# A change to a kernel

A Trainium2 kernel in raw Bass. Each change is traced through the code before it is run; then its result is given, and at the end why.

## The inputs

From the reference program:

~~~python
D_MODEL = 1024
BATCH = 1
SEQ = 256
DEPTH = 1
DEC_BATCH = 8
DEC_SEQ = 8
PAST_LEN = 2048
PAGE_SIZE = 128
D_MIX = D_MODEL
CONV_W = D_MIX // 2
CONV_GROUPS = 8
CONV_K = 3
LRU_W = D_MIX - CONV_W
LRU_HEADS = 8
LRU_HEAD_DIM = LRU_W // LRU_HEADS
LRU_CONV_K = 4
LRU_C = 8.0
N_EXPERTS = 32
TOP_K = 4
D_FF = D_MODEL
SWIGLU_LIMIT = 7.0
SWIGLU_ALPHA = 1.702
MOE_BLOCK = 128
LN_EPS = 1e-5
RMS_EPS = 1e-6
DEEPNORM_ALPHA = (2.0 * DEPTH) ** 0.25
DEEPNORM_BETA = (8.0 * DEPTH) ** -0.25
IN_COLS = 3 * CONV_W + 2 * LRU_W
kernel_name = "hybrid_conv_rglru_moe_decoder_step"
~~~

The reference program's inputs, by name, type and shape:

~~~text
x_prompt: float32 [1, 256, 1024]
x_sample: float32 [8, 8, 1024]
state_conv_a: float32 [1, 8, 2, 512]
state_conv_b: float32 [1, 8, 3, 512]
state_lru_h: float32 [1, 8, 512]
w_in: float32 [1, 1024, 2560]
conv_a_w: float32 [1, 3, 512]
conv_b_w: float32 [1, 4, 512]
conv_b_b: float32 [1, 512]
lru_wa: float32 [1, 8, 64, 64]
lru_ba: float32 [1, 512]
lru_wi: float32 [1, 8, 64, 64]
lru_bi: float32 [1, 512]
lru_lambda: float32 [1, 512]
gn_a: float32 [1, 512]
gn_b: float32 [1, 512]
w_out: float32 [1, 1024, 1024]
ln1_g: float32 [1, 1024]
ln1_b: float32 [1, 1024]
router_w: float32 [1, 1024, 32]
router_b: float32 [1, 32]
exp_w_gate: float32 [1, 32, 1024, 1024]
exp_b_gate: float32 [1, 32, 1024]
exp_w_up: float32 [1, 32, 1024, 1024]
exp_b_up: float32 [1, 32, 1024]
exp_w_down: float32 [1, 32, 1024, 1024]
exp_b_down: float32 [1, 32, 1024]
ln2_g: float32 [1, 1024]
ln2_b: float32 [1, 1024]
~~~

## The kernel

This version passes the check below. Parts that the changes do not touch are left out, as marked.

~~~python
import math
from contextlib import ExitStack
import concourse.bass as bass
from concourse import mybir
P = 128
D = 1024
CH = D // P
SEQ = 256
NB, DS = 8, 8
T = SEQ + NB * DS
TILES = [(0, 128), (128, 128), (256, 64)]
CW = 512
# ... lines 13 to 18 left out
NE, TOPK = 32, 4
UT = 64
MAXU = NE + T * TOPK // UT
TABW = MAXU + 2
HALF = D // 2
SLOTW = 4 * D
NSLOT = 6
# ... lines 26 to 28 left out
BELOW, TAKEN = -3e38, 3e38
X1_SHARES = (1, 2, 1)
# ... lines 31 to 33 left out
ROW_SA, ROW_SB, ROW_H0, ROW_LG, ROW_LB, ROWS = 13, 29, 53, 61, 63, 65
CHAN = 68
OUT_PA, OUT_PB, OUT_PH, OUT_SA, OUT_SB, OUT_SH, OUTS = 0, 2, 5, 6, 22, 46, 54
# ... lines 37 to 50 stand in the diff
    ALU, ACT, AX = mybir.AluOpType, mybir.ActivationFunctionType, mybir.AxisListType
    with ExitStack() as ctx:
        def sb(name, shape, dt=fp32):
            return ctx.enter_context(nc.sbuf_tensor(name, shape, dt))
        def sem(name):
            return ctx.enter_context(nc.semaphore(name))
        ring = sb("ring", [P, NSLOT, SLOTW])
        late_pad = sb("late_pad", [P, SLOTW])
        x = late_pad[:, 0:3 * D].rearrange("p (t n) -> p t n", n=D)
        ln_g = late_pad[:, 3 * D:4 * D]
        xT = sb("xT", [P, CH, T])
        ident = sb("ident", [P, P])
        ones = sb("ones", [P, P])
# ... lines 64 to 68 left out
        member = sb("member", [P, 3, UT], bf16)
# ... lines 70 to 76 left out
        iota_e = sb("iota_e", [P, NE])
        unit_base = sb("unit_base", [P, TABW])
        unit_steps = sb("unit_steps", [P, T // UT - 1])
        iota_s = sb("iota_s", [P, UT])
        part_1 = sb("part_1", [P, 1])
        router_w = sb("router_w", [P, CH, NE])
        router_b = sb("router_b", [P, NE])
        ln_b = sb("ln_b", [P, D])
        stats = sb("stats", [P, 3, 12])
        mean_var = sb("mean_var", [P, 3, 2])
        rstd = sb("rstd", [P, 3])
        shift = sb("shift", [P, 3])
        unit_expert = sb("unit_expert", [1, TABW], i32)
        units_through = sb("units_through", [1, NE], i32)
        last_unit = sb("last_unit", [1, 1], i32)
        AREA = 4 * SLOTW
        area = sb("area", [P, AREA])
        at = [0]
        def carve(parts, *dims):
            n = math.prod(dims)
            v = area[0:parts, at[0]:at[0] + n]
            at[0] += n
            assert at[0] <= AREA, at[0]
            return v if len(dims) == 1 else v.rearrange("p (a b) -> p a b", b=dims[1])
# ... lines 101 to 105 left out
        mult = carve(P, CT, OW)
# ... lines 107 to 118 left out
        sq_sum = carve(P, 2, T)
        mixT = sb("mixT", [P, CH, T])
        rms = sb("rms", [P, 6])[:, :]
# ... lines 122 to 129 stand in the diff
        gates_T = ln_b[:, HALF + HALF // 2:HALF + HALF // 2 + P + UT]
        down_bias = ln_b[:, 0:HALF]
        y_least = ln_b[:, HALF:HALF + HALF // 2].bitcast(bf16)
# ... lines 133 to 139 stand in the diff
        gsum = carve(P, 6)
# ... lines 141 to 151 stand in the diff
        expert_col = carve(P, 1)
        first_place = carve(P, 3)
        gate_rest = carve(P, 3, NE)
# ... lines 155 to 160 left out
        x_parts = [xT_flat[:, k * HALF:(k + 1) * HALF].bitcast(bf16) for k in range(5)] + \
            [mixT_flat[:, k * HALF:(k + 1) * HALF].bitcast(bf16) for k in range(3)]
        x_rows = mixT_flat[:, 3 * HALF:4 * HALF]
        xTu = mixT_flat[:, 4 * HALF:5 * HALF]
# ... lines 165 to 170 stand in the diff
            "params_in gatew_in router_in ln1_in ln2_in "
            "ident_ok four_ok consts_ok pads_ok bd_zero hist_ok "
# ... lines 173 to 185 left out
        slot_loaded = [sem(f"slot_loaded{i}") for i in range(NSLOT)]
        pad_loaded = [sem(f"pad_loaded{i}") for i in range(NSLOT)]
        x_in, x1_ok, ln2_ok = ([sem(f"{n}{t}") for t in range(3)] for n in ("x_in", "x1_ok", "ln2_ok"))
        arrived = [sem(f"arrived{c}") for c in range(CH)]
        piece_in = {3: {0: arrived[0], 3: arrived[1]}, 5: {0: arrived[2], 3: arrived[3]}}
        half_used = [sem(f"half_used{m}") for m in range(3)]
# ... lines 192 to 197 left out
        def slot_src(s, e):
            m = experts[s // 2]
            rows = m[e, (s % 2) * HALF:(s % 2 + 1) * HALF, :] if isinstance(e, int) else \
# ... lines 201 to 209 stand in the diff
        def sample_cols(v_, j):
            w_ = v_[:, j, S0:OW]
            return bass.AP(tensor=w_.tensor, offset=w_.offset, ap=[w_.ap[0], (SEG, NB), (1, DS)])
        @block.sync
        def _(sp):
            for t, (t0, n) in enumerate(TILES):
                src = a["x_prompt"][0, t0:t0 + n, :] if t < 2 else a["x_sample"].rearrange("b s d -> (b s) d")
                sp.dma_start(x[0:n, t, :], src).then_inc(x_in[t], 16)
            for i, (g, s) in enumerate(IN_GROUPS[:3]):
                group = ring[:, s, :].rearrange("p (c n) -> p c n", n=CW)
                if i == 0:
                    for c in range(CH):
                        sp.dma_start(group[:, c, :], w_in_v[:, c, g * CW:(g + 1) * CW])\
                            .then_inc(arrived[c] if c < CH - 1 else slot_loaded[s], 16)
# ... lines 224 to 226 left out
                sp.dma_start(group, w_in_v[:, :, g * CW:(g + 1) * CW]).then_inc(slot_loaded[s], 16)
# ... lines 228 to 236 left out
            for s in range(3):
                sp.dma_start(ring[:, s, :], slot_src(s, 0)).then_inc(slot_loaded[s], 16)
# ... lines 239 to 245 left out
            for i, (g, s) in enumerate(IN_GROUPS[3:]):
                sp.wait_ge(S["proj_done"], CT * (i + 1))
                sp.dma_start(ring[:, s, :].rearrange("p (c n) -> p c n", n=CW),
                             w_in_v[:, :, g * CW:(g + 1) * CW]).then_inc(slot_loaded[s], 16)
            sp.wait_ge(S["proj_done"], 3 * CT)
            sp.dma_start(slot(5), w_out_v[:, CT:CH, :]).then_inc(slot_loaded[5], 16)
            sp.wait_ge(S["proj_done"], 4 * CT)
            sp.dma_start(slot(3), w_out_v[:, 0:CT, :]).then_inc(slot_loaded[3], 16)
            sp.wait_ge(S["proj_done"], 5 * CT)
# ... lines 255 to 264 stand in the diff
            sp.wait_ge(S["states_sb"], 1)
            for name, col, n in (("prompt_conv_a", OUT_PA, 2), ("prompt_conv_b", OUT_PB, 3),
# ... lines 267 to 269 left out
                dst = a[name][0]
                if "conv" in name:
                    dst = dst.rearrange("b k c -> (b k) c")
                sp.dma_start(dst, states_out[col:col + n, :]).then_inc(S["states_dma"], 16)
            for t in range(3):
                sp.wait_ge(x1_ok[t], X1_SHARES[t])
            for g in range(4):
# ... lines 277 to 302 stand in the diff
                if s not in piece_in:
                    sp.dma_start(ring[:, s, :], slot_src(s, NE - 1)).then_inc(slot_loaded[s], 16)
# ... lines 305 to 308 left out
            sp.wait_ge(slot_loaded[4], 16 * (NE - 1 + PRIOR[4]))
# ... lines 310 to 316 left out
            for s in piece_in:
                for piece in piece_in[s].values():
                    sp.wait_ge(piece, 32)
                sp.sem_inc(slot_loaded[s], 16)
            for t, (t0, n) in enumerate(TILES):
                for h_ in range(2):
                    cols = slice(h_ * HALF, (h_ + 1) * HALF)
                    sp.wait_ge(ln2_ok[t], h_ + 1 if t < 2 else 1)
                    dst = a["y_prompt"][0, t0:t0 + n, cols] if t < 2 else \
                        a["y_sample"].rearrange("b s d -> (b s) d")[:, cols]
                    src = result[:, t, cols] if t < 2 else result[UT * h_:UT * h_ + UT, 2, 0:HALF]
                    sp.dma_start(dst, src).then_inc(S["out_dma"], 16)
# ... lines 329 to 331 left out
        def _(pool):
            g = nc.gpsimd
            step = [0]
            def settle(ins):
                step[0] += 1
                ins.then_inc(S["pool_step"], 1)
                pool.wait_ge(S["pool_step"], step[0])
# ... lines 339 to 387 left out
            for j in range(CT):
                last = put_samples(j, OUT_SA, 2, cv_pad[:, j, samples], SEG - 2)
# ... lines 390 to 427 stand in the diff
                    cols = slice(h_ * HALF, (h_ + 1) * HALF)
                    pool.wait_ge(S["ln2_scaled"], 2 * t + h_ + 1)
                    g.tensor_tensor(result[:, t, cols], result[:, t, cols], ln2_b[:, cols], ALU.add)\
                        .then_inc(ln2_ok[t], 1)
        @block.scalar
        def _(act):
            s_ = nc.scalar
            step = [0]
            def settle(ins):
                step[0] += 1
                ins.then_inc(S["act_step"], 1)
                act.wait_ge(S["act_step"], step[0])
# ... lines 440 to 511 left out
            def states_copied():
                act.wait_ge(S["states_psum"], 1)
                s_.copy(states_out, bank[2][0:OUTS, :]).then_inc(S["states_sb"], 1)
# ... lines 515 to 519 left out
            def logit_parts(t):
                n = TILES[t][1]
                act.wait_ge(S["part_psum"], NORM_ORDER.index(t) + 1)
                s_.copy(logit_part[:, t, 0:n], bank[LOGIT_BANKS[t]][:, 0:n]).then_inc(S["part_ok"], 1)
            def root(t):
                n = TILES[t][1]
                act.wait_ge(S["var_ok"], NORM_ORDER.index(t) + 1)
                s_.activation(rstd[0:n, t:t + 1], rstd[0:n, t:t + 1], ACT.Sqrt).then_inc(S["rstd_ok"], 1)
            def normed(t):
                n = TILES[t][1]
                act.wait_ge(S["shift_ok"], NORM_ORDER.index(t) + 1)
                s_.activation(x[0:n, t, :], x[0:n, t, :], ACT.Identity, bias=shift[0:n, t:t + 1],
                              scale=rstd[0:n, t:t + 1]).then_inc(S["norm_ok"], 1)
# ... lines 533 to 541 left out
            x1t(1, 1, 4)
            root(1)
# ... lines 544 to 562 stand in the diff
            act.wait_ge(S["rest_ok"], 3)
            s_.copy(x_parts[7][0:UT, :], rests[0][0:UT]).then_inc(S["mid_ok"], 1)
            s_.copy(x_parts[6][UT:P, :], rests[0][0:UT]).then_inc(S["mid_ok"], 1)
            act.wait_ge(S["banks_open"], 1)
            for t, (t0, n) in enumerate(TILES):
                for h_ in range(2):
                    s_.mul(sum_bank(t, h_), x[0:n, t, h_ * HALF:(h_ + 1) * HALF], ALPHA).then_inc(S["seeded"], 1)
# ... lines 570 to 577 left out
            act.wait_ge(S["tab_ok"], 1)
            n_last = act.value_load(last_unit[0:1, 0:1], min_val=NE - 1, max_val=MAXU - 1)
            def unit(u, more_to_come):
# ... lines 581 to 587 left out
                if more_to_come:
                    act.wait_ge(S["xu_psum"], u + 2)
                    s_.copy(xTu, bank[3][:, :]).then_inc(S["xu_ok"], 1)
# ... lines 591 to 604 left out
            for t in range(2):
# ... lines 606 to 608 left out
                for h_ in range(2):
                    cols = slice(h_ * HALF, (h_ + 1) * HALF)
# ... lines 611 to 616 left out
        def _(dve):
            v = nc.vector
            step = [0]
            def settle(ins):
                step[0] += 1
                ins.then_inc(S["dve_step"], 1)
                dve.wait_ge(S["dve_step"], step[0])
# ... lines 624 to 682 left out
            v.tensor_copy(bias_sel[:, :], four_ident[0:3 * NE, 0:1].to_broadcast([3 * NE, UT])).then_inc(S["sel_ok"], 1)
# ... lines 684 to 689 left out
            for dst, row in ((gained_w, ROW_LG), (shifted_w, ROW_LB)):
                for h_ in range(2):
                    part = slice(4 * h_, 4 * h_ + 4)
                    last = v.tensor_tensor(dst[:, part, :], router_w[:, part, :],
                                           chan[:, :, row + h_].unsqueeze(2).to_broadcast([P, 4, NE]), ALU.mult)
# ... lines 695 to 701 stand in the diff
                dve.wait_ge(S["proj_done"], 3 * CT + j + 1)
                v.tensor_tensor(cv_pad[:, j, HIST:S0], bank[j][:, 0:SEQ], gate_c[:, j, 0:SEQ], ALU.mult)\
# ... lines 704 to 710 left out
            v.scalar_tensor_tensor(mult, tmp, 1.0, mult, ALU.add, ALU.mult).then_inc(S["one_m"], 1)
# ... lines 712 to 722 left out
            v.tensor_tensor_scan(h, decay.rearrange("p c w -> p (c w)"), drive.rearrange("p c w -> p (c w)"),
                                 0.0, ALU.mult, ALU.add).then_inc(S["h_ok"], 1)
# ... lines 725 to 768 left out
            gated_a(1)
            dve.wait_ge(S["rmsb_psum"], 1)
# ... lines 771 to 778 stand in the diff
                n = TILES[t][1]
                for h_ in range(2):
                    src = banks[h_][0:n, :] if t < 2 else banks[h_][UT * h_:UT * h_ + UT, :]
# ... lines 782 to 798 left out
            def inverse_variance(t, n, s):
                settle(v.bn_aggr(mean_var[0:n, t, :], stats[0:n, t, :].rearrange("p (a b) -> p a b", b=6)))
                settle(v.tensor_scalar(rstd[0:n, t:t + 1], mean_var[0:n, t, 1:2], LN_EPS, None, ALU.add))
                v.reciprocal(rstd[0:n, t:t + 1], rstd[0:n, t:t + 1]).then_inc(S[s], 1)
# ... lines 803 to 813 stand in the diff
                v.scalar_tensor_tensor(dst[:, t, :], dst[:, t, :], rstd[:, t:t + 1], ln_b[:, :],
                                       ALU.mult, ALU.add).then_inc(x1_ok[t], 1)
            dve.wait_ge(S["ln1_in"], 32)
            def residual(t):
                n, i = TILES[t][1], NORM_ORDER.index(t)
                dve.wait_ge(S["out_psum"], i + 1)
# ... lines 820 to 823 left out
            def half_residual(t, h_, done):
                cols = slice(h_ * HALF, (h_ + 1) * HALF)
                dve.wait_ge(S["out_psum"], done)
                v.scalar_tensor_tensor(x[:, t, cols], bank[CONV_BANKS[t][h_]][:, :], rms[:, 3 + t:4 + t], x[:, t, cols],
                                       ALU.mult, ALU.add).then_inc(S["resid_ok"], 1)
                dve.wait_ge(S["resid_ok"], done)
                settle(v.bn_stats(stats[:, t, 6 * h_:6 * h_ + 6], x[:, t, cols]))
# ... lines 831 to 848 stand in the diff
            base_logits(2)
            dve.wait_ge(S["x1t_psum"], 1)
            affine(x, 0)
            half_residual(1, 1, 4)
            inverse_variance(1, P, "var_ok")
            best_experts(0)
# ... lines 855 to 883 stand in the diff
                              src[:, :, :].unsqueeze(2).to_broadcast([P, 3, 2, UT]))
# ... lines 885 to 891 stand in the diff
            settle(v.reduce_sum(gsum[:, 3:6], gate_of, AX.X))
            settle(v.reciprocal(gsum[:, 3:6], gsum[:, 3:6]))
            settle(v.tensor_tensor(gate_of, gate_of, gsum[:, 3:6].unsqueeze(2).to_broadcast([P, 3, NE]), ALU.mult))
# ... lines 895 to 899 left out
            dve.wait_ge(S["member_ok"], 1)
            gated_members(first_member, slice(0, 1))
            dve.wait_ge(S["tab_ok"], 1)
            dve.wait_ge(S["gathered"], 1)
            dve.wait_ge(S["gated_ok"], 1)
            for t in range(2):
                dve.wait_ge(S["hi_ok"], t + 1)
                v.tensor_tensor(rests[t], x[:, t, :], x_parts[3 * t], ALU.subtract).then_inc(S["rest_ok"], 1)
            dve.wait_ge(S["rest_ok"], 2)
            dve.wait_ge(S["mid_ok"], 1)
            v.tensor_tensor(x_parts[2], rests[0], x_parts[1], ALU.subtract).then_inc(S["parts_ok"], 1)
# ... lines 911 to 916 left out
            v.tensor_tensor(x_parts[5], rests[1], x_parts[4], ALU.subtract).then_inc(S["parts_ok"], 1)
# ... lines 918 to 921 left out
            n_last = dve.value_load(last_unit[0:1, 0:1], min_val=NE - 1, max_val=MAXU - 1)
            def unit(u, then=None):
                dve.wait_ge(S["gate_done"], u + 1)
                v.tensor_scalar(bank[0][:, :], bank[0][:, :], LIMIT, None, ALU.min).then_inc(S["gate_free"], 1)
# ... lines 926 to 932 stand in the diff
                v.tensor_scalar(bank[1][:, :], bank[1][:, :], LIMIT, -LIMIT, ALU.min, ALU.max)\
                    .then_inc(S["up_free"], 1)
                dve.wait_ge(S["up_free"], u + 1)
                dve.wait_ge(S["glu_ok"], u + 1)
                v.scalar_tensor_tensor(hid, bank[1][:, :], 1.0, hid, ALU.add, ALU.mult).then_inc(S["hid_ok"], 1)
                dve.wait_ge(S["spread_ok"], u + 1)
                if not then:
# ... lines 940 to 942 left out
                    v.reduce_sum(gate_slot[:, :], gate_part[:, :], AX.X).then_inc(S["gate_slot_ok"], 1)
                else:
                    v.reduce_sum(gate_slot[:, :], spread[:, :, 0:4], AX.XY).then_inc(S["gate_slot_ok"], 1)
# ... lines 946 to 948 left out
                    dve.wait_ge(S["member_ok"], u + 2)
                    gated_members(member, next_expert)
                    dve.wait_ge(S["y_hi_ok"], u + 1)
                    v.scalar_tensor_tensor(bank[1][:, :], bank[1][:, :], gate_slot[:, 0:1], y_parts[0],
                                           ALU.mult, ALU.subtract).then_inc(S["y_rest_ok"], 1)
# ... lines 954 to 960 stand in the diff
            for t in range(2):
                halves = [sum_bank(t, h_) for h_ in range(2)]
                dve.wait_ge(S["combined"], t + 1)
                moments(halves, t, P, "ln2_var")
                for h_ in range(2):
                    cols = slice(h_ * HALF, (h_ + 1) * HALF)
                    v.scalar_tensor_tensor(result[:, t, cols], halves[h_], mean_var[:, t, 0:1], ln2_g[:, cols],
                                           ALU.subtract, ALU.mult).then_inc(S["ln2_centred"], 1)
# ... lines 969 to 975 left out
            v.reciprocal(rstd[0:UT, 2:3], rstd[0:UT, 2:3]).then_inc(S["ln2_var"], 1)
# ... lines 977 to 983 left out
        def _(pe):
            mm = nc.tensor.matmul
# ... lines 986 to 1054 left out
            def out_product(t, banks, grp, s):
                t0, n = TILES[t]
# ... lines 1057 to 1077 left out
            def half_product(t, h_):
                t0, n = TILES[t]
# ... lines 1080 to 1097 left out
            def router(t, chunks, copied):
                t0, n = TILES[t]
# ... lines 1100 to 1105 left out
            def logit_sum(t):
                n = TILES[t][1]
                pe.wait_ge(S["part_ok"], NORM_ORDER.index(t) + 1)
                mm(bank[LOGIT_BANKS[t]][0:n, 0:NE], logit_part[:, t, 0:n], four_ident[:, :], start=True, stop=True)\
                    .then_inc(S["logit_psum"], 1)
            def stay_warm(n, b=6):
                for _ in range(n):
                    mm(bank[b][:, 0:CH * NE], ident[:, :], router_w[:, :, :].rearrange("p c e -> p (c e)"),
                       start=True, stop=True)
# ... lines 1115 to 1125 left out
            router(1, lower, 4)
            router(1, upper, 5).then_inc(S["part_psum"], 1)
# ... lines 1128 to 1135 stand in the diff
                    mm(bank[6][:, t * NE:(t + 1) * NE], ones_bf[:, :], chosen[:, t2, :],
                       start=t2 == 0, stop=False)
                before_it = earlier_bf[:, :] if t < 2 else earlier_twice[:, :, :].rearrange("p a n -> p (a n)")
# ... lines 1139 to 1144 left out
            def gather():
                for k in range(8):
                    for side in range(2):
                        last = mm(bank[3][side * UT:(side + 1) * UT, :], member[:, k // 3, :],
                                  x_parts[k][:, side * HALF:(side + 1) * HALF], start=k == 0, stop=k == 7,
# ... lines 1150 to 1159 stand in the diff
                for c in range(4):
                    last = nc.tensor.transpose(bank[b][:, c * P:(c + 1) * P],
                                               src.rearrange("p (k c) -> p c k", c=4)[:, c, :], ident[:, :])
                last.then_inc(S[s], 1)
# ... lines 1164 to 1188 stand in the diff
                    if not by_piece:
                        pe.wait_ge(slot_loaded[2 * m + hf], e * 16 + 16 * (PRIOR[2 * m + hf] + 1))
# ... lines 1191 to 1200 left out
                    if hf == 0:
                        last.then_inc(half_used[m], 1)
# ... lines 1203 to 1210 left out
            def gated_biases():
                pe.wait_ge(S["down_bias_in"], 64)
                for g, t, h_ in ((0, 0, 0), (1, 0, 1), (2, 1, 0), (3, 1, 1), (0, 2, 0), (1, 2, 1)):
                    rows = slice(g * NE, (g + 1) * NE)
                    cols = slice(0, P) if t < 2 else slice(P, P + UT)
# ... lines 1216 to 1226 left out
            def last_combine():
                pe.wait_ge(S["spread_ok"], n_last + 1)
                pe.wait_ge(S["y_ok"], n_last + 1)
                for t, (t0, n) in enumerate(TILES):
                    for h_ in range(2):
                        rows = slice(UT * h_, UT * h_ + UT)
                        last = mm(sum_bank(t, h_), spread_last[rows, t * GI + 4:t * GI + 4 + n], y_last[rows, :],
# ... lines 1234 to 1242 stand in the diff
                if more_to_come:
                    pe.wait_ge(S["gates_T_ok"], 1)
                    pe.wait_ge(S["parts_ok"], 3)
                    pe.wait_ge(S["low_zero"], 1)
                    pe.wait_ge(S["member_ok"], u + 2)
# ... lines 1248 to 1261 left out
            def later_units(first, end):
                with pe.Fori(first, end) as before:
                    e = pe.value_load(unit_expert[0:1, bass.ds(before + 1, 1)], min_val=0, max_val=NE - 1)
# ... lines 1265 to 1270 stand in the diff
            later_units(BIAS_AFTER, n_last - 1)
            e = pe.value_load(unit_expert[0:1, bass.ds(n_last, 1)], min_val=0, max_val=NE - 1)
            pe.wait_ge(S["spread_ok"], n_last)
# ... lines 1274 to 1297 left out
~~~

## The check

Each version is built for the chip and then run in the instruction-level simulator with its race detector on. The run must end, and the outputs must be finite and agree with the reference within bounds. A version can fail by a data race, a semaphore race, a deadlock, NaN or inf, wrong values, a read of memory that it has not written, or a refusal by the build. The simulator fills memory that was never written with NaN and refuses most reads of bytes that still belong to an earlier tile.

## Change 1, to the kernel above

~~~diff
--- before.py
+++ after.py
@@ -37,14 +37,17 @@
 IN_GROUPS = [(3, 3), (4, 4), (2, 5), (0, 3), (1, 4)]
 LRU_BANKS = [(4, 5), (6, 1), (0, 0)]
 CONV_BANKS = [(2, 3), (4, 5), (0, 0)]
-LOGIT_BANKS = [1, 7, 3]
+LOGIT_BANKS = [1, 4, 3]
+CONST_COL, COUNT_COL = UT, 2 * 128
 SUM_BANKS = [(5, 6), (7, 4), (2, 2)]
 PRIOR = [0, 0, 0, 3, 2, 2]
 FIRST_BANKS = (4, 5, 6, 7)
 NORM_ORDER = (0, 2, 1)
 GI = 4 + 128
 BIAS_AFTER = 20
-LOOP_END = 27
+EARLY, LATE, LATER_BY = slice(2, 10), slice(10, 18), 8
+LOOP_END = 28
+DIRECT = 2
 def hybrid_layer(nc, a):
     fp32, bf16 = mybir.dt.float32, mybir.dt.bfloat16
     i32, u32 = mybir.dt.int32, mybir.dt.uint32
@@ -122,8 +125,8 @@
         states = sb("states", [P, CT, 64])[:, :, :]
         pads = [area[:, i * SLOTW:(i + 1) * SLOTW] for i in range(4)] + [late_pad[:, :]]
         result = area[:, 0:3 * D].rearrange("p (t n) -> p t n", n=D)
-        ln2_g, ln2_b = (area[:, 3 * SLOTW + i * D:3 * SLOTW + (i + 1) * D] for i in range(2))
-        pair_g, pair_b = (area[:, 3 * SLOTW + 2 * D + i * HALF:3 * SLOTW + 2 * D + (i + 1) * HALF] for i in range(2))
+        ln2_g, ln2_b = (area[:, SLOTW + i * D:SLOTW + (i + 1) * D] for i in range(2))
+        pair_g, pair_b = (area[:, SLOTW + 2 * D + i * HALF:SLOTW + 2 * D + (i + 1) * HALF] for i in range(2))
         unit_area = sb("unit_area", [P, 4 * HALF])
         place = sb("place", [P, 3, NE])[:, :, :]
         gate_of = sb("gate_of", [P, 3, NE])[:, :, :]
@@ -133,7 +136,6 @@
         area, AREA = unit_area, 4 * HALF
         at[0] = 0
         logit_part = carve(P, 3, P)
-        logits = carve(P, 3, NE + 8 - TOPK)
         replaced = carve(P, 3, NE + 8 - TOPK)
         top_v = carve(P, 3, 8)
         exps = carve(P, 3, NE)
@@ -141,11 +143,15 @@
         gained_w = carve(P, CH, NE)
         shifted_w = logit_part[:, 0:2, :].rearrange("p t (a e) -> p (t a) e", e=NE)
         const_part = carve(P, 2 * NE)
-        logit_const = carve(P, 2 * NE)
+        logit_offset = carve(P, NE)
         logit_base = carve(P, 3, NE)
         more = carve(P, NE, T // UT - 1)
         n_more = carve(P, NE)
         ends = carve(P, NE + 1)
+        more_at = carve(P, NE)
+        swapped = carve(P, LATER_BY)
+        moved = carve(P, LATER_BY)
+        start_of = carve(P, NE)
         pos = carve(P, 3, NE)
         first_member = carve(P, 3, UT)
         ended = carve(P, NE)
@@ -165,6 +171,7 @@
         states_out = mixT_flat[0:OUTS, 0:CW]
         bias_raw = mixT_flat[0:3 * NE, 0:2 * D].rearrange("p (m n) -> p m n", m=2)
         chosen = sb("chosen", [P, 3, NE], bf16)
+        expert_at = sb("expert_at", [1, NE], i32)
         gate_part = sb("gate_part", [P, 3])
         bank = [ctx.enter_context(nc.psum_tensor(f"bank{i}", [P, 512], fp32)) for i in range(8)]
         S = {n: sem(n) for n in (
@@ -201,9 +208,11 @@
                 m[bass.ds(e, 1), (s % 2) * HALF:(s % 2 + 1) * HALF, :].rearrange("o k n -> (o k) n")
             return rows.rearrange("(p c) n -> p (c n)", p=P)
         def pad_of(e, s):
-            return pads[(NSLOT * (e - 1) + s) % len(pads)]
+            return pads[(NSLOT * (e - 1) + s - DIRECT) % len(pads)]
         def slot(s):
             return ring[:, s, :].rearrange("p (c n) -> p c n", n=D)
+        def logits(t):
+            return bank[LOGIT_BANKS[t]][:, 0:NE + 8 - TOPK]
         def sum_bank(t, h_):
             b = bank[SUM_BANKS[t][h_]]
             return b[:, :] if t < 2 else b[UT * h_:UT * h_ + UT, :]
@@ -255,10 +264,10 @@
             sp.dma_start(ring[:, 4, :], slot_src(4, 0)).then_inc(slot_loaded[4], 16)
             sp.wait_ge(S["sqa_ok"], 1)
             sp.wait_ge(S["states_ok"], 1)
-            for s in range(3):
+            for s in range(DIRECT, DIRECT + 3):
                 sp.dma_start(pad_of(1, s), slot_src(s, 1)).then_inc(pad_loaded[s], 16)
             sp.wait_ge(S["rmsa_psum"], 1)
-            sp.dma_start(pad_of(1, 3), slot_src(3, 1)).then_inc(pad_loaded[3], 16)
+            sp.dma_start(pad_of(1, 5), slot_src(5, 1)).then_inc(pad_loaded[5], 16)
             for s, done, n in ((5, "lru_psum", 3), (3, "out_psum", 4)):
                 sp.wait_ge(S[done], n)
                 sp.dma_start(ring[:, s, :], slot_src(s, 0)).then_inc(slot_loaded[s], 16)
@@ -277,26 +286,35 @@
                 h_ = g % 2
                 sp.dma_start(down_bias[g * NE:(g + 1) * NE, :], a["exp_b_down"][0][:, h_ * HALF:(h_ + 1) * HALF])\
                     .then_inc(S["down_bias_in"], 16)
-            def pad_load(s, e, dst):
+            def pad_load(s, e, dst, expert):
                 if s < NSLOT - 1:
                     sp.wait_ge(slot_loaded[s + 1], e * 16 + 16 * PRIOR[s + 1])
                 else:
                     sp.wait_ge(slot_loaded[0], e * 16 + 16)
                 sp.sem_inc(S["sp_step"], 1)
-                sp.dma_start(dst, slot_src(s, e)).then_inc(pad_loaded[s], 16)
+                sp.dma_start(dst, slot_src(s, expert)).then_inc(pad_loaded[s], 16)
+            sp.wait_ge(S["tab_ok"], 1)
+            used = sp.value_load(units_through[0:1, 0:1], min_val=1, max_val=MAXU)
+            for s, done in ((0, half_used[0]), (1, S["gate_done"])):
+                sp.wait_ge(done, used)
+                sp.sem_inc(S["sp_step"], 1)
+                sp.dma_start(ring[:, s, :], slot_src(s, 1)).then_inc(slot_loaded[s], 16)
             sp.wait_ge(S["seeded"], 6)
             sp.wait_ge(S["parts_ok"], 3)
-            sp.dma_start(pad_of(1, 4), slot_src(4, 1)).then_inc(pad_loaded[4], 16)
-            pad_load(5, 1, pad_of(1, 5))
-            with sp.Fori(2, LOOP_END, len(pads)) as e:
+            second = sp.value_load(expert_at[0:1, 2:3], min_val=0, max_val=NE - 1)
+            sp.dma_start(pad_of(2, 0), slot_src(0, second)).then_inc(pad_loaded[0], 16)
+            for s in range(1, NSLOT):
+                pad_load(s, 2, pad_of(2, s), second)
+            with sp.Fori(3, LOOP_END, len(pads)) as e:
                 for k in range(len(pads)):
+                    expert = sp.value_load(expert_at[0:1, bass.ds(e + k, 1)], min_val=0, max_val=NE - 1)
                     for s in range(NSLOT):
-                        pad_load(s, e + k, pad_of(2 + k, s))
+                        pad_load(s, e + k, pad_of(3 + k, s), expert)
             for last in range(LOOP_END, NE - 1):
                 for s in range(NSLOT):
-                    pad_load(s, last, pad_of(last, s))
+                    pad_load(s, last, pad_of(last, s), last)
             for s in range(3):
-                pad_load(s, NE - 1, pad_of(NE - 1, s))
+                pad_load(s, NE - 1, pad_of(NE - 1, s), NE - 1)
             used = sp.value_load(units_through[0:1, NE - 2:NE - 1], min_val=1, max_val=MAXU)
             for s, done in ((3, S["up_done"]), (4, half_used[2]), (5, S["y_done"])):
                 sp.wait_ge(done, used)
@@ -390,38 +408,43 @@
             last.then_inc(S["states_ok"], 1)
             pool.wait_ge(S["ln1_in"], 32)
             pool.wait_ge(S["norm_ok"], 1)
+            pool.wait_ge(x1_ok[0], 1)
             settle(g.tensor_tensor(x[0:UT, 2, :], x[0:UT, 2, :], ln_g[0:UT, :], ALU.mult))
             g.tensor_tensor(x[0:UT, 2, :], x[0:UT, 2, :], ln_b[0:UT, :], ALU.add).then_inc(x1_ok[2], 1)
             pool.wait_ge(x1_ok[2], 1)
             pool.wait_ge(S["norm_ok"], 2)
-            settle(g.tensor_tensor(x[:, 1, HALF:], x[:, 1, HALF:], ln_g[:, HALF:], ALU.mult))
-            settle(g.tensor_tensor(x[:, 1, HALF:], x[:, 1, HALF:], ln_b[:, HALF:], ALU.add))
-            pool.sem_inc(x1_ok[1], 1)
+            for h_ in range(2):
+                cols = slice(h_ * HALF, (h_ + 1) * HALF)
+                settle(g.tensor_tensor(x[:, 1, cols], x[:, 1, cols], ln_g[:, cols], ALU.mult))
+                g.tensor_tensor(x[:, 1, cols], x[:, 1, cols], ln_b[:, cols], ALU.add).then_inc(x1_ok[1], 1)
+            pool.wait_ge(x1_ok[1], 2)
             pool.wait_ge(S["out_psum"], 4)
             g.memset(x_parts[7][UT:P, :], 0.0).then_inc(S["low_zero"], 1)
             pool.wait_ge(S["tab_ok"], 1)
             pool.wait_ge(S["parts_ok"], 3)
             pool.wait_ge(S["low_zero"], 1)
-            def move_pads(e, before, src, slots=NSLOT):
+            def move_pads(e, before, src, slots=range(NSLOT)):
                 used = pool.value_load(units_through[0:1, before], min_val=1, max_val=MAXU)
                 freed = (half_used[0], S["gate_done"], half_used[1], S["up_done"], half_used[2], S["y_done"])
-                for s in range(slots):
-                    pool.wait_ge(pad_loaded[s], e * 16)
+                for s in slots:
+                    pool.wait_ge(pad_loaded[s], (e - (s < DIRECT)) * 16)
                     pool.wait_ge(freed[s], used)
                     pool.sem_inc(S["pool_step"], 1)
-                    before_it = (s - 1) % NSLOT
-                    pool.wait_ge(slot_loaded[before_it], (e - (s == 0)) * 16 + 16 * (PRIOR[before_it] + 1))
-                    pool.sem_inc(S["pool_step"], 1)
+                    if s > slots[0] or s == 0:
+                        before_it = (s - 1) % NSLOT
+                        pool.wait_ge(slot_loaded[before_it], (e - (s == 0)) * 16 + 16 * (PRIOR[before_it] + 1))
+                        pool.sem_inc(S["pool_step"], 1)
                     for c in range(3):
                         g.tensor_copy(ring[:, s, c * D:(c + 1) * D], src(s)[:, c * D:(c + 1) * D])
                     g.tensor_copy(ring[:, s, 3 * D:], src(s)[:, 3 * D:]).then_inc(slot_loaded[s], 16)
-            move_pads(1, slice(0, 1), lambda s: pad_of(1, s))
-            with pool.Fori(2, LOOP_END, len(pads)) as e:
+            move_pads(1, slice(0, 1), lambda s: pad_of(1, s), range(DIRECT, NSLOT))
+            move_pads(2, slice(1, 2), lambda s: pad_of(2, s))
+            with pool.Fori(3, LOOP_END, len(pads)) as e:
                 for k in range(len(pads)):
-                    move_pads(e + k, bass.ds(e + (k - 1), 1), lambda s, k=k: pad_of(2 + k, s))
+                    move_pads(e + k, bass.ds(e + (k - 1), 1), lambda s, k=k: pad_of(3 + k, s))
             for last in range(LOOP_END, NE - 1):
                 move_pads(last, slice(last - 1, last), lambda s, last=last: pad_of(last, s))
-            move_pads(NE - 1, slice(NE - 2, NE - 1), lambda s: pad_of(NE - 1, s), 3)
+            move_pads(NE - 1, slice(NE - 2, NE - 1), lambda s: pad_of(NE - 1, s), range(3))
             pool.wait_ge(S["ln2_in"], 96)
             for t in range(2):
                 for h_ in range(2):
@@ -544,19 +567,24 @@
             logit_parts(2)
             logit_parts(1)
             normed(1)
-            states_copied()
             for i, t in enumerate(NORM_ORDER):
+                if i == 2:
+                    states_copied()
                 act.wait_ge(S["top_ok"], i + 1)
-                s_.activation(exps[:, t, :], logits[:, t, 0:NE], ACT.Exp, bias=gsum[:, t:t + 1])\
+                s_.activation(exps[:, t, :], logits(t)[:, 0:NE], ACT.Exp, bias=gsum[:, t:t + 1])\
                     .then_inc(S["exp_ok"], 1)
-            act.wait_ge(S["out_psum"], 4)
-            for t, (t0, n) in enumerate(TILES):
+            def high_part(t):
+                n = TILES[t][1]
                 act.wait_ge(x1_ok[t], X1_SHARES[t])
                 s_.copy(x_parts[3 * t][0:n, :], x[0:n, t, :]).then_inc(S["hi_ok"], 1)
+            act.wait_ge(S["out_psum"], 4)
+            high_part(0)
             act.wait_ge(S["gathered"], 1)
             s_.copy(x_rows, bank[3][:, :]).then_inc(S["rows_ok"], 1)
             act.wait_ge(S["xu_psum"], 1)
             s_.copy(xTu, bank[3][:, :]).then_inc(S["xu_ok"], 1)
+            high_part(1)
+            high_part(2)
             for t in range(2):
                 act.wait_ge(S["rest_ok"], t + 1)
                 s_.copy(x_parts[3 * t + 1], rests[t]).then_inc(S["mid_ok"], 1)
@@ -695,7 +723,6 @@
             settle(last)
             v.reduce_sum(const_part[:, 0:NE], gained_w.rearrange("p c e -> p e c"), AX.X)
             v.reduce_sum(const_part[:, NE:], shifted_w.rearrange("p c e -> p e c"), AX.X)
-            v.memset(logits[:, :, NE:], BELOW)
             dve.wait_ge(S["gelu_t"], 1)
             settle(v.scalar_tensor_tensor(gl, arg, 1.0, gl, ALU.add, ALU.mult))
             def masked_v(j):
@@ -771,8 +798,7 @@
             inv_rms_in(0, "rmsb_in")
             gated_a(2)
             gated_a(3)
-            v.tensor_copy(logit_const[:, 0:NE], bank[7][:, UT:UT + NE])
-            v.tensor_tensor(logit_const[:, NE:], bank[7][:, UT + NE:UT + 2 * NE], router_b[:, :], ALU.add)
+            v.tensor_tensor(logit_offset, bank[7][:, CONST_COL + NE:CONST_COL + 2 * NE], router_b[:, :], ALU.add)
             dve.wait_ge(S["squared"], 1)
             v.reduce_sum(sq_sum[:, 1, :], sq.rearrange("p c t -> p t c"), AX.X).then_inc(S["sqa_ok"], 1)
             def add_product(t, banks, col, s):
@@ -803,11 +829,11 @@
             def base_logits(t):
                 n, i = TILES[t][1], NORM_ORDER.index(t)
                 dve.wait_ge(S["rstd_ok"], i + 1)
-                v.scalar_tensor_tensor(shift[0:n, t:t + 1], mean_var[0:n, t, 0:1], -1.0, rstd[0:n, t:t + 1],
-                                       ALU.mult, ALU.mult).then_inc(S["shift_ok"], 1)
+                v.tensor_scalar(shift[0:n, t:t + 1], mean_var[0:n, t, 0:1], rstd[0:n, t:t + 1], -1.0,
+                                ALU.mult, ALU.mult).then_inc(S["shift_ok"], 1)
                 dve.wait_ge(S["shift_ok"], i + 1)
-                settle(v.scalar_tensor_tensor(logit_base[0:n, t, :], logit_const[0:n, 0:NE], shift[0:n, t:t + 1],
-                                              logit_const[0:n, NE:], ALU.mult, ALU.add))
+                settle(v.scalar_tensor_tensor(logit_base[0:n, t, :], bank[7][0:n, CONST_COL:CONST_COL + NE],
+                                              shift[0:n, t:t + 1], logit_offset[0:n], ALU.mult, ALU.add))
             def affine(dst, t):
                 settle(v.scalar_tensor_tensor(dst[:, t, :], dst[:, t, :], mean_var[:, t, 0:1], ln_g[:, :],
                                               ALU.subtract, ALU.mult))
@@ -831,18 +857,21 @@
             def best_experts(t):
                 n, i = TILES[t][1], NORM_ORDER.index(t)
                 dve.wait_ge(S["logit_psum"], i + 1)
-                settle(v.scalar_tensor_tensor(logits[0:n, t, 0:NE], bank[LOGIT_BANKS[t]][0:n, 0:NE], rstd[0:n, t:t + 1],
+                settle(v.scalar_tensor_tensor(logits(t)[0:n, 0:NE], logits(t)[0:n, 0:NE], rstd[0:n, t:t + 1],
                                               logit_base[0:n, t, :], ALU.mult, ALU.add))
                 if n < P:
-                    settle(v.tensor_copy(logits[n:P, t, 0:NE], logits[0:n, t, 0:NE]))
-                settle(v.max(top_v[:, t, :], logits[:, t, 0:NE]))
+                    settle(v.tensor_copy(logits(t)[n:P, 0:NE], logits(t)[0:n, 0:NE]))
+                v.memset(logits(t)[:, NE:], BELOW)
+                settle(v.max(top_v[:, t, :], logits(t)[:, 0:NE]))
                 settle(v.memset(top_v[:, t, TOPK:], BELOW))
-                settle(v.match_replace(replaced[:, t, :], top_v[:, t, :], logits[:, t, :], TAKEN))
-                v.tensor_tensor(chosen[:, t, :], replaced[:, t, 0:NE], logits[:, t, 0:NE], ALU.not_equal)\
+                settle(v.match_replace(replaced[:, t, :], top_v[:, t, :], logits(t), TAKEN))
+                v.tensor_tensor(chosen[:, t, :], logits(t)[:, 0:NE], replaced[:, t, 0:NE], ALU.not_equal)\
                     .then_inc(S["chosen_ok"], 1)
                 v.tensor_scalar(gsum[:, t:t + 1], top_v[:, t, 0:1], -1.0, None, ALU.mult).then_inc(S["top_ok"], 1)
             residual(0)
             settle(v.memset(ends[:, 0:1], 0.0))
+            place_of_row = bank[6][:, COUNT_COL:COUNT_COL + UT]
+            settle(v.tensor_scalar(place_of_row, iota_s[:, :], 1.0, None, ALU.add))
             residual(2)
             half_residual(1, 0, 3)
             base_logits(0)
@@ -855,29 +884,43 @@
             base_logits(1)
             best_experts(2)
             best_experts(1)
-            dve.wait_ge(S["norm_ok"], 2)
-            settle(v.tensor_tensor(x[:, 1, 0:HALF], x[:, 1, 0:HALF], ln_g[:, 0:HALF], ALU.mult))
-            v.tensor_tensor(x[:, 1, 0:HALF], x[:, 1, 0:HALF], ln_b[:, 0:HALF], ALU.add).then_inc(x1_ok[1], 1)
-            def members(dst, where, u):
+            def members(where, u):
                 for t in range(3):
-                    last = v.tensor_scalar(dst[:, t, :], iota_s[:, :], unit_base[:, u], where(t),
+                    last = v.tensor_scalar(member[:, t, :], iota_s[:, :], unit_base[:, u], where(t),
                                            ALU.add, ALU.is_equal)
                 last.then_inc(S["member_ok"], 1)
             dve.wait_ge(S["rank_psum"], 1)
             rank = bank[6][:, 0:3 * NE].rearrange("p (t e) -> p t e", e=NE)
             settle(v.scalar_tensor_tensor(first_place[:, :], rank[:, :, 0], 1.0, chosen[:, :, 0], ALU.add, ALU.mult))
-            members(first_member, lambda t: first_place[:, t:t + 1], slice(0, 1))
+            for t in range(3):
+                last = v.tensor_scalar(first_member[:, t, :], place_of_row, first_place[:, t:t + 1], None,
+                                       ALU.is_equal)
+            last.then_inc(S["member_ok"], 1)
             counts = bank[6][:, 3 * NE:4 * NE]
             settle(v.tensor_tensor(more, counts.unsqueeze(2).to_broadcast([P, NE, T // UT - 1]),
                                    unit_steps[:, :].unsqueeze(1).to_broadcast([P, NE, T // UT - 1]), ALU.is_gt))
+            v.reduce_sum(more_at, more, AX.X)
             settle(v.reduce_sum(n_more, more, AX.X))
-            settle(v.tensor_tensor_scan(ends[:, 1:NE + 1], n_more, ones[:, 0:NE], 0.0, ALU.add, ALU.add))
+            v.tensor_tensor(swapped, n_more[:, EARLY], n_more[:, LATE], ALU.is_gt)
+            v.tensor_tensor(more_at[:, EARLY], n_more[:, EARLY], n_more[:, LATE], ALU.min)
+            settle(v.tensor_tensor(more_at[:, LATE], n_more[:, EARLY], n_more[:, LATE], ALU.max))
+            settle(v.tensor_tensor_scan(ends[:, 1:NE + 1], more_at, ones[:, 0:NE], 0.0, ALU.add, ALU.add))
+            v.tensor_copy(start_of, ends[:, 0:NE])
+            v.tensor_copy(expert_at[:, :], iota_e[0:1, :])
             v.tensor_copy(units_through[:, :], ends[0:1, 1:NE + 1])
             v.tensor_scalar(last_unit[:, :], ends[0:1, NE:NE + 1], -1.0, None, ALU.add)
             v.tensor_scalar(ended, ends[:, 1:NE + 1], part_1[:, 0:1], None, ALU.is_lt)
-            settle(v.scalar_tensor_tensor(pos, ends[:, 0:NE].unsqueeze(1).to_broadcast([P, 3, NE]), float(UT),
+            settle(v.tensor_tensor(moved, ends[:, LATE], ends[:, EARLY], ALU.subtract))
+            v.reduce_sum(expert_col, ended, AX.X).then_inc(S["expert_col_ok"], 1)
+            settle(v.tensor_tensor(moved, moved, swapped, ALU.mult))
+            v.scalar_tensor_tensor(expert_at[:, EARLY], swapped[0:1], float(LATER_BY), iota_e[0:1, EARLY],
+                                   ALU.mult, ALU.add)
+            v.scalar_tensor_tensor(expert_at[:, LATE], swapped[0:1], float(-LATER_BY), iota_e[0:1, LATE],
+                                   ALU.mult, ALU.add)
+            v.tensor_tensor(start_of[:, EARLY], ends[:, EARLY], moved, ALU.add)
+            settle(v.tensor_tensor(start_of[:, LATE], ends[:, LATE], moved, ALU.subtract))
+            settle(v.scalar_tensor_tensor(pos, start_of.unsqueeze(1).to_broadcast([P, 3, NE]), float(UT),
                                           rank, ALU.mult, ALU.add))
-            v.reduce_sum(expert_col, ended, AX.X).then_inc(S["expert_col_ok"], 1)
             settle(v.scalar_tensor_tensor(place, pos, 1.0, chosen[:, :, :], ALU.add, ALU.mult))
             def gated_members(src, e):
                 v.tensor_copy(scatter[:, :, :].rearrange("p t (h s) -> p t h s", h=2),
@@ -885,7 +928,7 @@
                 v.tensor_copy(gate_and_ident[:, :, 0:4].unsqueeze(2), gate_parts[:, :, e, :])\
                     .then_inc(S["gated_ok"], 1)
             dve.wait_ge(S["expert_psum"], 1)
-            v.tensor_scalar(unit_expert[:, :], bank[0][0:1, 0:TABW], float(NE - 1), None, ALU.min)\
+            v.tensor_scalar(unit_expert[:, :], bank[1][0:1, 0:TABW], float(NE - 1), None, ALU.min)\
                 .then_inc(S["tab_ok"], 1)
             dve.wait_ge(S["exp_ok"], 3)
             settle(v.tensor_tensor(gate_of, exps, chosen[:, :, :], ALU.mult))
@@ -926,7 +969,7 @@
                 if then:
                     next_expert, next_unit = then
                     dve.wait_ge(S["gated_ok"], u + 1)
-                    members(member, lambda t: place[:, t, next_expert], next_unit)
+                    members(lambda t: place[:, t, next_expert], next_unit)
                 dve.wait_ge(S["sig_done"], u + 1)
                 v.tensor_tensor(hid, bank[0][:, :], sig, ALU.mult).then_inc(S["glu_ok"], 1)
                 dve.wait_ge(S["up_done"], u + 1)
@@ -954,7 +997,8 @@
                     dve.wait_ge(S["y_mid_ok"], u + 1)
                     v.tensor_tensor(y_parts[2], bank[1][:, :], y_parts[1], ALU.subtract).then_inc(S["y_ok"], 1)
             with dve.Fori(0, n_last) as u:
-                e = dve.value_load(unit_expert[0:1, bass.ds(u + 1, 1)], min_val=0, max_val=NE - 1)
+                at_place = dve.value_load(unit_expert[0:1, bass.ds(u + 1, 1)], min_val=0, max_val=NE - 1)
+                e = dve.value_load(expert_at[0:1, bass.ds(at_place, 1)], min_val=0, max_val=NE - 1)
                 unit(u, (bass.ds(e, 1), bass.ds(u + 1, 1)))
             unit(n_last)
             dve.wait_ge(S["ln2_in"], 96)
@@ -1128,8 +1172,7 @@
             logit_sum(2)
             logit_sum(1)
             states_rows()
-            stay_warm(4)
-            pe.wait_ge(S["states_sb"], 1)
+            stay_warm(8)
             pe.wait_ge(S["chosen_ok"], 3)
             for t, (t0, n) in enumerate(TILES):
                 for t2 in range(t):
@@ -1150,10 +1193,13 @@
                                   skip_group_check=True)
                 last.then_inc(S["gathered"], 1)
             def first_gather():
-                for t, (t0, n) in enumerate(TILES):
+                for t in NORM_ORDER:
+                    n = TILES[t][1]
                     for side in range(2):
+                        if t == 1:
+                            pe.wait_ge(x1_ok[t], side + 1)
                         last = mm(bank[3][side * UT:(side + 1) * UT, :], first_member[0:n, t, :],
-                                  x[0:n, t, side * HALF:(side + 1) * HALF], start=t == 0, stop=t == 2,
+                                  x[0:n, t, side * HALF:(side + 1) * HALF], start=t == 0, stop=t == 1,
                                   skip_group_check=True)
                 last.then_inc(S["gathered"], 1)
             def transposed(b, src, s):
@@ -1164,25 +1210,29 @@
             def open_bank(b):
                 return mm(bank[b][:, :], ones_bf[0:3 * NE, :], bias_parts[:, 0, 0:HALF], start=True, stop=True)
             pe.wait_ge(S["bias_split"], 1)
-            for b in (5, 7, 4, 2):
+            for b in (5, 7):
                 open_bank(b)
-            for t in range(3):
-                pe.wait_ge(x1_ok[t], X1_SHARES[t])
+            for t in (0, 2):
+                pe.wait_ge(x1_ok[t], 1)
+            pe.wait_ge(S["exp_ok"], 2)
             pe.wait_ge(S["member_ok"], 1)
             first_gather()
-            pe.wait_ge(S["expert_col_ok"], 1)
-            mm(bank[0][0:1, 0:TABW], expert_col[0:TABW, :], ident[0:TABW, 0:TABW], start=True, stop=True)\
-                .then_inc(S["expert_psum"], 1)
-            open_bank(6).then_inc(S["banks_open"], 1)
+            pe.wait_ge(S["states_sb"], 1)
+            open_bank(2)
             pe.wait_ge(S["rows_ok"], 1)
             transposed(3, x_rows, "xu_psum")
+            pe.wait_ge(S["exp_ok"], 3)
+            open_bank(4)
+            pe.wait_ge(S["expert_col_ok"], 1)
+            mm(bank[1][0:1, 0:TABW], expert_col[0:TABW, :], ident[0:TABW, 0:TABW], start=True, stop=True)\
+                .then_inc(S["expert_psum"], 1)
             def gates_transposed():
+                pe.wait_ge(S["tab_ok"], 1)
+                open_bank(6).then_inc(S["banks_open"], 1)
                 pe.wait_ge(S["gated_ok"], 1)
                 for t, (t0, n) in enumerate(TILES):
                     last = nc.tensor.transpose(bank[3][0:NE, t0:t0 + n], gate_of[0:n, t, :], ident[0:n, 0:n])
                 last.then_inc(S["gates_T_psum"], 1)
-            pe.wait_ge(S["tab_ok"], 1)
-            n_last = pe.value_load(last_unit[0:1, 0:1], min_val=NE - 1, max_val=MAXU - 1)
             def product(b, m, left, s, e, between=None, pieces=False):
                 for hf in range(2):
                     by_piece = pieces and 2 * m + hf in piece_in
@@ -1234,9 +1284,9 @@
                                   start=False, stop=True, skip_group_check=True)
                     last.then_inc(S["combined"], 1)
             def unit(u, e, results=None, more_to_come=True):
-                pe.wait_ge(S["xu_ok"], u + 1)
                 pe.wait_ge(S["sel_ok"], u + 1)
                 biased(0, 0)
+                pe.wait_ge(S["xu_ok"], u + 1)
                 product(0, 0, xTu, "gate_done", e, between=results)
                 biased(1, 1).then_inc(S["gu_bias_used"], 1)
                 product(1, 1, xTu, "up_done", e, pieces=not more_to_come)
@@ -1265,6 +1315,7 @@
                     pe.wait_ge(S["spread_ok"], before + 1)
                     unit(before + 1, e, lambda: combine(before))
             unit(0, 0, gates_transposed)
+            n_last = pe.value_load(last_unit[0:1, 0:1], min_val=NE - 1, max_val=MAXU - 1)
             pe.wait_ge(S["seeded"], 6)
             later_units(0, BIAS_AFTER)
             gated_biases()
~~~

### Trace

1. Hunks in order.
   - Constants: `LOGIT_BANKS[1]` goes from 7 to 4. `CONST_COL`=64, `COUNT_COL`=256, `EARLY`, `LATE`, `LOOP_END`=28 and `DIRECT`=2 are new.
   - `ln2_g`/`pair_g` move from pad 3 to pad 1.
   - Carves: SBUF `logits` is dropped, `logit_const` becomes `logit_offset`, small tiles are added, and `expert_at` is its own i32 tensor.
   - `pad_of` shifts by two; `logits(t)` is now PSUM.
   - SP: place 1 slots 0 and 1 load straight into the ring, and pads start at slot 2.
   - Pool: it takes both halves of tile 1, and `move_pads` takes a slot range.
   - ACT: `states_copied` is later and the high parts are split around the gather.
   - DVE: logits in PSUM, `place_of_row` in bank 6, experts swapped by place, `expert_at` lookup.
   - PE: `open_bank` spread out, expert table in bank 1, `first_gather` in NORM_ORDER, `n_last` read later.

2. Carve space. `unit_area` holds 2048 floats. Removed: 108 for logits and 32 net for the constants. Added: 32+8+8+32=80. The sum falls. `expert_at` adds 128 bytes; the SBUF total cannot be formed from the printed lines.

3. Pads. `pad_of(e,s)`=(6(e-1)+s-2)%5. Place 1, slots 2..5 give pads 0,1,2,3. Place 2 slot 0 gives pad 4 (`late_pad`, holding x), issued after `seeded` 6 and `parts_ok` 3. Place 2 slot 1 gives pad 0, last used by (1,2). `pad_load(1,2,..)` waits `slot_loaded[2]` ≥ 32, which is exactly the move of (1,2). Slot 5 of place 2 gives pad 4, last used by (2,0); the wait is `slot_loaded[0]` ≥ 48, counting place 0, the direct load and the move of place 2. The general predecessor is (e-1,s+1), which matches the wait.

4. Loop bounds. `Fori(3, 28, 5)` runs 3,8,13,18,23 with k to 4, so it covers 3..27. Static places are 28,29,30, then 31. Six times five is a multiple of five, so `pad_of(3 + k, s)` holds on every trip. Pool has the same bounds.

5. Pool counts. Does `pad_loaded[0]` keep step? The wait is (e-1)*16: place 2 needs 16 and has one load; place 31 needs 480 and has thirty. Slots 2..5 need e*16; place 2 needs 32, with loads for places 1 and 2. For place 2 slot 0, `slot_loaded[5]` ≥ 16+48=64: place 0 makes 48, place 1 makes 64. For place 1, s=2 skips the predecessor wait and s=3 waits `slot_loaded[2]` ≥ 32. The counts agree.

6. Direct loads. SP waits `half_used[0]` ≥ used and `gate_done` ≥ used, with used = units of place 0. PE has then finished reading both slots. Pool's next increment of `slot_loaded[0]` waits for units through place 1, which PE can finish only after the direct load arrived. No two increments compete. Could SP blocking here deadlock? Place 0's units use slots loaded before, and the down-bias DMAs were issued earlier, so no circle forms.

7. Pad 1 for ln2. Last uses: place 30 gives pads 2,3,4,0,1,2, and place 31 gives 3,4,0. Pad 1 ends at (30,4). `sp.wait_ge(slot_loaded[4], 16 * (NE - 1 + PRIOR[4]))` = 528, and place 30 makes slot 4 reach 16*(31+2)=528. `result` lies in pad 0, last read for (31,2); `combined` follows a PE use of that slot, so it is ordered.

8. Swap arithmetic. For i in 2..9 swapped: `more_at` takes the minimum early and the maximum late; `expert_at[i]`=i+8 and `expert_at[i+8]`=i. `start_of[i]`=ends[i]+(ends[i+8]-ends[i])=ends[i+8], and the converse gives ends[i]. Each expert starts where its place starts. `unit_expert` counts ended places, so PE's slot thresholds go by place. DVE translates place to expert for `place[:, t, next_expert]` and the gates; SP translates for weights. Places 0, 1 and 18+ are fixed, matching static `slot_src(s, 1)`, `slot_src(s, last)` and NE-1. `expert_at` is complete before `tab_ok`, which SP awaits.

9. Logits in PSUM. `scalar_tensor_tensor` takes bank and SBUF `logit_base`; `tensor_tensor` takes the bank and SBUF `replaced`. One PSUM tensor each, as the Trainium skill's PSUM page demands, with fp32 writes. The base computation reads bank 7 and SBUF `logit_offset`: also one. All 36 columns are written before `match_replace`: 32 logits, 64 rows copied for tile 2, then the memset, in order before a settled `max`.

10. Banks 1, 3, 4 lifetimes. ACT reads them in `exps`. `first_gather` writes bank 3 after `exp_ok` 2 (tiles 0 and 2). `open_bank(4)` and the table in bank 1 follow `exp_ok` 3. Bank 4 as conv bank was read by `half_residual(1, 0, 3)`, earlier than the tile 1 router, which needs that residual. Bank 7 constants are read in `base_logits(1)`, before `chosen_ok` 3 and so before `open_bank(7)`. Where the x1 transposes go is left out.

11. Bank 6. `place_of_row` sits at columns 256..319; `stay_warm` writes 0..255 and ranks 0..127. Starting matmuls clear bits, not data, on the PSUM page, so it survives. The visible `stay_warm(8)` follows `logit_sum(1)`, which depends on later DVE work, so it does not meet the DVE write. Other PE lines are not printed; a same-bank collision there cannot be judged. `open_bank(6)` comes after `tab_ok`, hence after `pos` has read the ranks.

12. Tile 1 and the gather. Pool increments `x1_ok[1]` once per half, left first; PE waits `side + 1`. Start at t=0 and stop at t=1 match NORM_ORDER (0,2,1), each side on its own quadrants. `first_member` compares iota+1 with place+1, as `unit_base` for unit 0 presumably did.

13. Is there a cycle? ACT states copy needs `states_psum`, which PE issues before `chosen_ok`. PE then awaits `exp_ok` 2, the gather, `states_sb`, `rows_ok`, `exp_ok` 3 and `expert_col_ok`; DVE raises the last without PE beyond `rank_psum`. DVE then gets `expert_psum`, raises `tab_ok`, then `gated_ok`. PE awaits these inside `gates_transposed`, between halves of unit 0. `banks_open` comes there, before ACT's wait, which needs only `rest_ok` first. No circle. `n_last` is read after that `tab_ok` wait.

14. `biased(0, 0)` before `xu_ok`. Does unit u's DVE still read bank 0? PE's down product needs `hid`, made after `glu_ok`, so those reads are over. For unit 0 the table moved to bank 1, and `biased(1, 1)` follows the `tab_ok` wait. The high parts go 0,1,2, matching `hi_ok` t+1.

15. Weighing. All printed counts, bounds and index swaps agree. The riskiest access is `place_of_row` in bank 6 together with the constants held in bank 7, since transposes are partly unseen; for the printed warm-ups the chain through `logit_sum(1)` closes it. A bank conflict would be the first alternative. The forecast is a pass.

Verdict before the run: it passes the check (chance of passing: 75 in 100).

### Result

The version passed the check. It also gave the right result on a Trainium2 chip.

## Why change 1 passed

A near version failed with a data race:

~~~text
PsumBankConflict: PSUM bank conflict (core 0): PE WRITE(bank3) and the earlier Activation READ(bank3) both use PSUM bank 3, partitions 0-31, and nothing orders them: the earlier instruction is Activation instruction #84 and engine PE is only synchronized with Activation instructions through #82.
Prior Instruction I-1480 : ACT Activation wait:S[top_ok]>=2 out=[dt.float32@unit_area_set+580:[[2048, 128], [1, 32]]] in=[dt.float32@bank3_set:[[512, 128], [1, 32]], dt.float32@unit_area_set+614:[[2048, 128], [1, 1]], 1, 0] func=ActivationFunctionType.Exp  update:S[exp_ok]++1
[cut]
~~~

From that version to this one:

~~~diff
--- before.py
+++ after.py
@@ -568,6 +568,7 @@
             logit_parts(1)
             normed(1)
-            states_copied()
             for i, t in enumerate(NORM_ORDER):
+                if i == 2:
+                    states_copied()
                 act.wait_ge(S["top_ok"], i + 1)
                 s_.activation(exps[:, t, :], logits(t)[:, 0:NE], ACT.Exp, bias=gsum[:, t:t + 1])\
@@ -1173,5 +1174,4 @@
             states_rows()
             stay_warm(8)
-            pe.wait_ge(S["states_sb"], 1)
             pe.wait_ge(S["chosen_ok"], 3)
             for t, (t0, n) in enumerate(TILES):
@@ -1215,6 +1215,8 @@
             for t in (0, 2):
                 pe.wait_ge(x1_ok[t], 1)
+            pe.wait_ge(S["exp_ok"], 2)
             pe.wait_ge(S["member_ok"], 1)
             first_gather()
+            pe.wait_ge(S["states_sb"], 1)
             open_bank(2)
             pe.wait_ge(S["rows_ok"], 1)
~~~

The logits now stay in PSUM, so ACT's `Exp` reads `logits(t)` directly. With `LOGIT_BANKS = [1, 4, 3]` and `NORM_ORDER = (0, 2, 1)`, the second `Exp` reads bank 3, the bank `first_gather` overwrites. `chosen_ok` and `member_ok` are DVE counts and say nothing of that ACT read.

`pe.wait_ge(S["exp_ok"], 2)` before `first_gather()` covers banks 1 and 3; `exp_ok` 3 covers bank 4 before `open_bank(4)` and the table in bank 1; `states_sb` covers bank 2 before `open_bank(2)`.

The near version lacked the first wait. Its message names the `Exp` at `top_ok` 2 reading bank 3 as Activation #84, against a PE write of bank 3, with PE synchronized only through #82. The PE instruction is not printed: likely `first_gather`. #82 is likely `states_copied()`, which stood before the loop and which PE awaited through `states_sb`.

The rule comes from the message and the Trainium skill's PSUM page: two engines on one bank and quadrant must be ordered, reads included. Before the change `Exp` read logits from SBUF, so no such wait was needed.

The trace in hindsight. The forecast was right. Step 10 decided it: "`first_gather` writes bank 3 after `exp_ok` 2". Step 13 is false in "ACT's wait, which needs only `rest_ok` first": ACT's printed waits before `banks_open` also include `x1_ok`, `gathered` and `xu_psum`. None of them depends on `banks_open`, so no cycle follows. Step 1 lists `LOOP_END` among the new constants, though it existed and only went from 27 to 28. The pad, place and semaphore counts of steps 2 to 7 recount correctly. Step 12 guessed at `unit_base` ("presumably"). Step 11 left the unprinted PE lines open, and step 10 the x1 transposes; the passing run settles both for the simulator's checks. Step 13 placed `gates_transposed` between halves, though the call inside `product` is left out.

To carry over. When an intermediate moves from SBUF into a PSUM bank, list every engine that now reads it there, and check that the next writer of that bank is synchronized with each reader's read, directly or through an engine that waited for it, not only with the engine that produced the data.
